# A change to a kernel

A Trainium2 kernel in raw Bass. Each change is traced through the code before it is run; then its result is given, and at the end why.

## The inputs

From the reference program:

~~~python
D_MODEL = 1024
BATCH = 1
SEQ = 256
DEPTH = 2
N_A_LAYERS = (DEPTH + 1) // 2
N_B_LAYERS = DEPTH // 2
N_DENSE = (DEPTH + 1) // 2
N_MOE = DEPTH // 2
MLA_HEADS = 8
QK_NOPE = 128
QK_ROPE = 64
V_HEAD = 128
Q_LORA = 384
KV_LORA = 256
ROPE_THETA = 10000.0
Q_BLOCK = 128
SWA_HEADS = 16
SWA_KV_HEADS = 2
SWA_HEAD_DIM = 64
WINDOW = 128
BLOCK = 128
REL_BUCKETS = 32
REL_MAX_DIST = 128
D_FF = 2816
N_EXPERTS = 8
TOP_K = 2
D_FF_EXPERT = 3584
EPS = 1e-6
NEG_INF = -1e30
kernel_name = "yoco_mla_swa_sink_t5_moe_trunk"
_drawn_inputs = setup_inputs
def setup_inputs(seed: int = 0) -> dict:
    key = jax.random.key(seed)
    ks = iter(jax.random.split(key, 40))
    f32 = jnp.float32
    def w(shape, fan_in):
        return jax.random.normal(next(ks), shape, f32) * (fan_in ** -0.5)
    def gain(shape):
        return 1.0 + 0.1 * jax.random.normal(next(ks), shape, f32)
    def small(shape, s=0.02):
        return s * jax.random.normal(next(ks), shape, f32)
    x = jax.random.normal(next(ks), (BATCH, SEQ, D_MODEL), f32)
    offset = jax.random.randint(next(ks), (BATCH, 1), 0, 1024, dtype=jnp.int32)
    positions = (offset + jnp.arange(SEQ, dtype=jnp.int32)[None, :]).astype(jnp.int32)
    kvw = SWA_KV_HEADS * SWA_HEAD_DIM
    return {
        "x": x,
        "positions": positions,
        "mla_w_in": w((N_A_LAYERS, D_MODEL, Q_LORA + KV_LORA + QK_ROPE), D_MODEL),
        "mla_g_q": gain((N_A_LAYERS, Q_LORA)),
        "mla_g_kv": gain((N_A_LAYERS, KV_LORA)),
        "mla_w_uq": w((N_A_LAYERS, Q_LORA, MLA_HEADS * (QK_NOPE + QK_ROPE)), Q_LORA),
        "mla_w_ukv": w((N_A_LAYERS, KV_LORA, MLA_HEADS * (QK_NOPE + V_HEAD)), KV_LORA),
        "mla_w_o": w((N_A_LAYERS, MLA_HEADS * V_HEAD, D_MODEL), MLA_HEADS * V_HEAD),
        "kv_g": gain((D_MODEL,)),
        "kv_w": w((D_MODEL, 2 * kvw), D_MODEL),
        "kv_b": small((2 * kvw,)),
        "swa_w_q": w((N_B_LAYERS, D_MODEL, SWA_HEADS * SWA_HEAD_DIM), D_MODEL),
        "swa_b_q": small((N_B_LAYERS, SWA_HEADS * SWA_HEAD_DIM)),
        "swa_sinks": small((N_B_LAYERS, SWA_HEADS), 0.5),
        "swa_w_o": w((N_B_LAYERS, SWA_HEADS * SWA_HEAD_DIM, D_MODEL), SWA_HEADS * SWA_HEAD_DIM),
        "swa_b_o": small((N_B_LAYERS, D_MODEL)),
        "rel_bias": small((REL_BUCKETS, SWA_HEADS), 0.5),
        "g_attn": gain((DEPTH, D_MODEL)),
        "g_ffn": gain((DEPTH, D_MODEL)),
        "ffn_w_gate": w((N_DENSE, D_MODEL, D_FF), D_MODEL),
        "ffn_w_up": w((N_DENSE, D_MODEL, D_FF), D_MODEL),
        "ffn_w_down": w((N_DENSE, D_FF, D_MODEL), D_FF),
        "moe_w_router": w((N_MOE, D_MODEL, N_EXPERTS), D_MODEL),
        "moe_w_gate": w((N_MOE, N_EXPERTS, D_MODEL, D_FF_EXPERT), D_MODEL),
        "moe_w_up": w((N_MOE, N_EXPERTS, D_MODEL, D_FF_EXPERT), D_MODEL),
        "moe_w_down": w((N_MOE, N_EXPERTS, D_FF_EXPERT, D_MODEL), D_FF_EXPERT),
        "g_final": gain((D_MODEL,)),
    }
def setup_inputs(seed=0):
    import zlib
    import numpy as np
    out = dict(_drawn_inputs(seed))
    spreads = {}
    factors = {'swa_b_q': 5.837, 'swa_sinks': 7.107}
    for name, (base, spread) in spreads.items():
        noise = np.random.default_rng([zlib.crc32(name.encode()), seed]).standard_normal(out[name].shape)
        drawn = base * np.exp(spread * noise) if base else spread * noise
        out[name] = __import__('jax').numpy.asarray(drawn.astype(out[name].dtype))
    for name, factor in factors.items():
        out[name] = (out[name] * factor).astype(out[name].dtype)
    return out
~~~

## The kernel

This version passes the check below. Parts that the changes do not touch are left out, as marked.

~~~python
from contextlib import ExitStack
import numpy as np
import concourse.bass as bass
from concourse import mybir
ALU = mybir.AluOpType
ACT = mybir.ActivationFunctionType
AX = mybir.AxisListType
F32 = mybir.dt.float32
F32R = mybir.dt.float32r
BF16 = mybir.dt.bfloat16
I32 = mybir.dt.int32
U32 = mybir.dt.uint32
P = 128
D = 1024
KD = D // P
S = 256
# ... lines 17 to 19 left out
MH, NOPE, ROPE, VH = 8, 128, 64, 128
# ... lines 21 to 23 left out
AH, KVH, HD = 16, 2, 64
G = AH // KVH
# ... lines 26 to 30 left out
FCH = (DFF + FC - 1) // FC
# ... lines 32 to 34 left out
TILES = HALF_F // P
GROUPS = ((0, 5), (5, 10), (10, TILES))
SLOTS = 96
# ... lines 38 to 44 left out
PIECE = HALF_F
LAPS = 16
FIRST_AT = 12
C_ID, C_TRI, C_ONE, C_MLA, C_WIN, C_IOTA = 0, 128, 256, 384, 768, 1024
# ... lines 49 to 81 left out
class Semaphores:
    def __init__(self, sem):
# ... lines 84 to 160 left out
        self.sq_ready = sem("sq_ready")
        self.bo_added = sem("bo_added")
        self.sscore_mm = sem("sscore_mm")
        self.ss_ready = sem("ss_ready")
# ... lines 165 to 168 left out
        self.spT_mm = sem("spT_mm")
        self.spT_ready = sem("spT_ready")
        self.spv_mm = sem("spv_mm")
        self.soT_ready = sem("soT_ready")
# ... lines 173 to 201 left out
def build(nc, x, positions, w_in, g_q, g_kv, w_uq, w_ukv, w_o, kv_g, kv_w, kv_b, swa_w_q, swa_b_q,
          swa_sinks, swa_w_o, swa_b_o, rel_bias, g_attn, g_ffn, f_gate, f_up, f_down, w_router,
          e_gate, e_up, e_down, g_final, consts, out):
    with ExitStack() as ctx:
# ... lines 206 to 212 left out
        ps = ctx.enter_context(nc.psum_tensor("ps", [P, 8, 512], F32))
# ... lines 214 to 229 left out
        sinks_h = sb("sinks_h", [P, AH])
        sinks = sb("sinks", [P, AH])
# ... lines 232 to 237 left out
        ident = cst[:, C_ID:C_ID + P]
# ... lines 239 to 241 left out
        def carve(n, pattern=None, **dims):
            v = arena[:, used[0]:used[0] + n]
            used[0] += n
            return v.rearrange(pattern, **dims) if pattern else v
        cq = carve(TT * QL, "p (t n) -> p t n", t=TT)
        ckv = carve(TT * KVL, "p (t n) -> p t n", t=TT)
        cqT = carve(3 * S, "p (k n) -> p k n", k=3)
        ckvT = carve(2 * S, "p (k n) -> p k n", k=2)
        qT = carve(MH * S, "p (k n) -> p k n", k=MH)
        qr = carve(TT * MH * ROPE, "p (t n) -> p t n", t=TT)
        qrT = carve(4 * S, "p (k n) -> p k n", k=4)
        krT = carve(S)
        kr = carve(TT * P, "p (t n) -> p t n", t=TT)
        probs = carve(MH * 3 * P, "p (k n) -> p k n", k=MH)
        pT = carve(2 * 3 * P, "p (k n) -> p k n", k=2)
        cosn = carve(TT * 2 * HALF, "p (t n) -> p t n", t=TT)
        ang = carve(6 * TT * HALF, "p (a t n) -> p a t n", a=6, t=TT)
        rtmp = carve(2 * MH * HALF, "p (a n) -> p a n", a=2)
        mstat = carve(MH * 8, "p (k n) -> p k n", k=MH)
        QK_BANK = (2, 3, 6, 7, 6, 7, 6, 7)
        kT = xn[:].rearrange("p t n -> p (t n)").rearrange("p (k n) -> p k n", k=MH)
        v_rows = xT[:].rearrange("p k n -> p (k n)").rearrange("p (t n) -> p t n", t=TT)
        oT = xT2
        used[0] = 2 * 6 * S
        fhhT_hi = over("fhhT_hi", [P, 6, S], "arena", 0)
        fhhT_lo = over("fhhT_lo", [P, 6, S], "arena", 6 * S)
        xT_hi = over("xT_hi", [P, KD, S], "xT", 0)
        xT_lo = over("xT_lo", [P, KD, S], "xT2", 0)
        w_hi = over("w_hi", [P, 2, SLOT // 2], "ring", 5 * SLOT)
        w_lo = over("w_lo", [P, 2, SLOT // 2], "ring", 6 * SLOT)
        fhh = carve(2 * FC, "p (a n) -> p a n", a=2)
        fsg = carve(2 * FC, "p (a n) -> p a n", a=2)
        BIAS0 = used[0]
        bias0 = carve(AH * P, "p (k n) -> p k n", k=AH)
        bias1 = carve(AH * S, "p (k n) -> p k n", k=AH)
        onehot = sb("onehot", [P, 2, 3, P], BF16)
        assert used[0] <= 12288
        posq_i = sb("posq_i", [P, S], I32)
        posq = sb("posq", [P, S])
        posk_i = sb("posk_i", [P, 96], I32)
        posk = sb("posk", [P, 96])
        tabs_h = sb("tabs_h", [P, 2, 64])
        tabs = sb("tabs", [P, 64])
        tab_parts = sb("tab_parts", [P, 3, 64], BF16)
        used[0] = 0
        SCATTER_BANK = (6, 7, 6, 7)
        SWO_BANK = (5, 3, 0, 1)
# ... lines 289 to 298 stand in the diff
        sstat = carve(8 * 2 * AH, "p (a b n) -> p a b n", a=8, b=2)
        soT = xT2
        bo_row = xn[:, 0, :]
        used[0] = 0
        sel = carve(TT * SLOTS, "p (t n) -> p t n", t=TT)
        selg = carve(TT * SLOTS, "p (t n) -> p t n", t=TT)
        sgt = carve(TT * P, "p (t n) -> p t n", t=TT)
        xgT = carve(KD * SLOTS, "p (k n) -> p k n", k=KD)
        hh = carve(HALF_F)
        sg = carve(2 * CH, "p (a n) -> p a n", a=2)
        hhT = carve(2 * TILES * SLOTS, "p (a j n) -> p a j n", a=2, j=TILES)
        ysb = carve(D)
        gfin = xT2[:].rearrange("p k n -> p (k n)")[:, 0:D]
        AHEAD = (LAPS, LAPS + 1)
        ahead = arena[:, 12288 - 2 * PIECE:12288].rearrange("p (a n) -> p a n", a=2)
        assert used[0] <= 12288 - 2 * PIECE
        BIAS_ROUNDS = S // 8
        def rows_of(w):
            return w.rearrange("(k p) n -> p k n", p=P)
        win, wuq, wukv, wo = (rows_of(w[0]) for w in (w_in, w_uq, w_ukv, w_o))
        fg, fu, fd = (rows_of(w[0]) for w in (f_gate, f_up, f_down))
        kvw, swq, swo = rows_of(kv_w), rows_of(swa_w_q[0]), rows_of(swa_w_o[0])
        stream = [
            ("win_q", win[:, :, 0:QL], KD, QL, s.latq_mm, 2),
            ("win_kv", win[:, :, QL:QL + KVL + ROPE], KD, KVL + ROPE, s.latkv_mm, 2),
            ("uq0", wuq[:, :, 0:768], 3, 768, s.qrope_mm, 2),
            ("uq1", wuq[:, :, 768:1536], 3, 768, s.qrope_mm, 4),
            ("ukv", wukv, 2, 2048, s.ukv_v_mm, 4),
            ("wo0", wo[:, :, 0:512], KD, 512, s.wo_mm, 4),
            ("wo1", wo[:, :, 512:1024], KD, 512, s.wo_mm, 4),
        ]
        def f_cols(c):
            return min(FC, DFF - c * FC)
        units = []
        for c in range(FCH):
            nk = SLOT // 2 // f_cols(c)
            for kind in "gu":
                units += [(kind, c, k0, nk, f_cols(c)) for k0 in range(0, KD, nk)]
            if c >= 1:
                units += [("d", c - 1, half, f_cols(c - 1) // P, 512) for half in range(2)]
        units.append(("d", FCH - 1, 0, f_cols(FCH - 1) // P, D))
        NU = len(units)
        def units_of(kind, c):
            return [q for q, u in enumerate(units) if u[0] == kind and u[1] == c]
        downs = [(c, t, half, units_of("d", c)[half]) for c in range(FCH - 1) for half in range(2) for t in range(TT)]
# ... lines 344 to 360 left out
        def ffn_piece(kind, c):
            name, n, last = "f%s%d" % (kind, c), f_cols(c), units_of(kind, c)[-1]
            if kind == "d":
                return (name, fd[:, 4 * c:4 * c + n // P, :], n // P, D, s.wlo_ready, last + 1)
            return (name, (fg if kind == "g" else fu)[:, :, c * FC:c * FC + n], KD, n, s.wlo_ready, last + 1)
# ... lines 366 to 396 left out
        pieces += [("d", half, part) for half in range(2) for part in range(8)]
# ... lines 398 to 413 left out
        def down_row(r):
            c0 = (place(2 * LAPS) + D * r) % (LAPS * PIECE)
            return whole[:, c0:c0 + D]
# ... lines 417 to 426 left out
        def hidden_T_place(part, c, t):
            j0 = 0 if c < FCH - 1 else 4
            return part[:, j0:j0 + f_cols(c) // P, t * P:(t + 1) * P]
        def hidden_T_rows(part, c):
            j0 = 0 if c < FCH - 1 else 4
            return part[:, j0:j0 + f_cols(c) // P, :]
        def hidden_T_bank(c, t):
            c0 = 0 if c < FCH - 1 else t * f_cols(c)
            return ps[:, 4, c0:c0 + f_cols(c)].rearrange("p (j n) -> p j n", n=P)
# ... lines 436 to 439 left out
        def _(sp):
# ... lines 441 to 462 left out
            def piece_of_expert(m, expert):
                kind, half, part = pieces[m]
                if kind == "d":
                    return ed[:, expert, half, part * PIECE:(part + 1) * PIECE]
                return (eg if kind == "g" else eu)[:, expert, part, half * HALF_F:(half + 1) * HALF_F]
            def room_for(i, m, first):
                if m < LAPS:
                    if not first:
# ... lines 471 to 485 left out
            def load_item(i, expert, first):
                for m in range(NP):
                    if first and m == 10:
                        sp.wait_ge(s.spT_mm, AH)
                        for n, ma in enumerate(AHEAD):
                            sp.dma_start(ahead[:, n, :], piece_of_expert(ma, expert)).then_inc(s.ahead_loaded, 16)
                    if first and m in AHEAD:
                        continue
                    room_for(i, m, first)
                    if pieces[m][0] != "d":
                        sp.dma_start(piece(m), piece_of_expert(m, expert)).then_inc(s.piece_landed[m % LAPS], 16)
                    elif m % 2 == 1:
                        _, half, part = pieces[m]
                        sp.dma_start(whole[:, place(m - 1):place(m - 1) + 2 * PIECE],
                                     ed[:, expert, half, (part - 1) * PIECE:(part + 1) * PIECE]).then_inc(s.piece_landed[(m - 1) % LAPS], 16)
# ... lines 501 to 513 left out
        def _(pool):
            more = [
# ... lines 516 to 518 left out
                (sinks_h[:], swa_sinks[0:1, :].to_broadcast([P, AH])),
# ... lines 520 to 539 left out
            for kk in range(4):
                c = slice(AH * kk, AH * kk + AH)
# ... lines 542 to 561 left out
        def _(act):
# ... lines 563 to 569 left out
            act.copy(vecT[:], ps[:, 0, 0:V_N]).then_inc(s.vecT_ready, 1)
# ... lines 571 to 579 left out
            for u in range(8):
                if u == 2:
# ... lines 582 to 585 left out
                    act.copy(krT, ps[:, 1, 0:S]).then_inc(s.krT_ready, 1)
                act.wait_ge(s.qk_mm, u + 1)
                dst = qT if u < 4 else kT
                act.copy(dst[:, 2 * (u % 4):2 * (u % 4) + 2, :], ps[:, QK_BANK[u], :].rearrange("p (k n) -> p k n", k=2)).then_inc(s.qk_ready, 1)
            for n in range(4):
                t, half = n // 2, n % 2
                act.wait_ge(s.ukv_v_mm, n + 1)
                act.copy(v_rows[:, t, half * 512:(half + 1) * 512], ps[:, n, :]).then_inc(s.v_ready, 1)
            for i in range(MH + 1):
# ... lines 595 to 601 left out
                if i >= 1:
# ... lines 603 to 605 left out
                    act.copy(pT[:, (i - 1) % 2, :], ps[:, 4 + (i - 1) % 2, 0:3 * P]).then_inc(s.pT_ready, 1)
            def w_hi_part(q):
                w, hi, _ = unit_of_weights(q)
                weights_here(act, "f%s%d" % units[q][:2])
                if q >= 2:
                    act.wait_ge(*used_up(q - 2))
                act.copy(hi, w).then_inc(s.whi_ready, 1)
            w_hi_part(0)
            w_hi_part(1)
            for t in range(TT):
                act.wait_ge(s.h_attn0, 2 * t + 2)
                squares(t)
                for b in range(2):
                    act.wait_ge(s.xg_ready, 2 * t + b + 1)
                    act.copy(xT_hi[:, 4 * b:4 * b + 4, t * P:(t + 1) * P], x_gained(t, b)).then_inc(s.xhi_ready, 1)
            for q in range(2, NU + 2):
                if q < NU:
                    w_hi_part(q)
                kind, c = units[q - 2][:2]
                if kind == "g" and q - 2 == units_of("g", c)[-1]:
                    n = f_cols(c)
                    act.wait_ge(*used_up(q - 2))
                    if c >= 1:
                        act.wait_ge(s.fhh_ready, 2 * c)
                    for t in range(TT):
                        act.activation(fsg[:, t, 0:n], ps[:, 2 * t, 0:n], ACT.Silu).then_inc(s.fsg_ready, 1)
                for c, t in rows_T_of(q - 2):
                    act.wait_ge(s.ftr_mm, both_or(c, t))
                    if 1 <= c < FCH - 1:
                        act.wait_ge(*used_up(units_of("d", c - 1)[-1]))
                    act.copy(hidden_T_place(fhhT_hi, c, t), hidden_T_bank(c, t)).then_inc(s.fhhT_hi_ready, 1)
            for t in range(TT):
                act.wait_ge(s.fh_added, 4 * FCH - 2 * (TT - 1 - t))
                squares(t)
            act.wait_ge(s.kT_mm, 2)
            act.activation(skT, ps[:, 4, 0:S], ACT.Identity, bias=gcol(V_KVB, 0)).then_inc(s.kT_ready, 1)
            for t in range(TT):
                act.wait_ge(s.sv_mm, t + 1)
                act.copy(sv[:, t, :], ps[:, 7 if t == 0 else 5, 0:P]).then_inc(s.sv_ready, 1)
            def sq_evac(u):
                act.wait_ge(s.sq_mm, u + 1)
                for j in range(2):
                    g = 2 * u + j
                    act.activation(sqT[:, g, :], ps[:, Q_BANK[u], j * S:(j + 1) * S], ACT.Identity, bias=gcol(V_BQ, g)).then_inc(s.sq_ready, 1)
            def sexp(i):
                act.wait_ge(s.snegmax_ready, i // 4 + 1)
                if i % 4 == 0:
                    act.activation(sstat[:, 3, :, i:i + 4], sstat[:, 2, :, i:i + 4], ACT.Exp).then_inc(s.esink_ready, 1)
                act.activation(bias0[:, i, :], bias0[:, i, :], ACT.Exp, bias=sstat[:, 1, 0, i:i + 1],
# ... lines 655 to 692 stand in the diff
            act.wait_ge(s.gate_arg, 1)
            act.activation(rt[:, :, 49:50], rt[:, :, 48:49], ACT.Exp).then_inc(s.gate_exp, 1)
            def silu_part(i, n, narrow):
                c, a = n % 4, n % 2
                act.wait_ge(s.gu_mm, i * 8 + (n + 2))
                act.wait_ge(s.hh_ready, i * 8 + max(n - 1, 0) + 1)
                if narrow:
                    act.activation(sg[0:NARROW, a, :], ps[64:64 + NARROW, c, 0:CH], ACT.Silu).then_inc(s.sg_ready, 2)
                    return
                q = 64 * (c % 2)
                act.activation(sg[0:64, a, :], ps[q:q + 64, 4 + c // 2, 0:CH], ACT.Silu).then_inc(s.sg_ready, 1)
                act.activation(sg[64:SLOTS, a, :], ps[SLOTS:P, c, 0:CH], ACT.Silu).then_inc(s.sg_ready, 1)
            def hhT_evac(i, half, n, narrow):
                act.wait_ge(s.tr_mm, i * 6 + (3 * half + n + 2))
                m = NARROW if narrow else SLOTS
                j0, j1 = GROUPS[n]
                src = ps[:, T_BANK[half][n], 0:(j1 - j0) * SLOTS].rearrange("p (j n) -> p j n", j=j1 - j0)
                act.copy(hhT[:, half, j0:j1, 0:m], src[:, :, 0:m]).then_inc(s.hhT_ready, 1)
            act.sem_inc(s.sg_ready, 1)
            act.sem_inc(s.hhT_ready, 1)
            act.sem_inc(s.y_ready_a, 1)
            act.sem_inc(s.sgt_ready, 1)
            act.wait_ge(s.gath_mm, 2)
            act.copy(xgT[:, 4:8, :].rearrange("p k n -> p (k n)"), ps[:, GATHER_BANK + 1, 0:4 * SLOTS]).then_inc(s.xgT_ready_a, 2)
            act.wait_ge(s.counts_ready, 1)
            items = act.value_load(n_items[0:1, 0:1], min_val=NE, max_val=ITEMS_MAX)
            def act_item(i, narrow):
                act.wait_ge(s.sgt_mm, i + 2)
                act.copy(sgt[0:SLOTS].rearrange("p t n -> p (t n)"), ps[0:SLOTS, 7, 0:S]).then_inc(s.sgt_ready, 1)
                for half in range(2):
                    for c in range(4):
                        silu_part(i, 4 * half + c, narrow)
                    for n in range(3):
                        hhT_evac(i, half, n, narrow)
                act.wait_ge(s.gath_mm, i + 3)
                act.copy(xgT[:, 4:8, :].rearrange("p k n -> p (k n)"), ps[:, GATHER_BANK + 1, 0:4 * SLOTS]).then_inc(s.xgT_ready_a, 1)
                act.wait_ge(s.down_mm, i * (2 * TILES) + (2 * TILES + 1))
                if narrow:
                    act.copy(ysb[0:NARROW, 0:512], ps[0:NARROW, DOWN_BANK, :]).then_inc(s.y_ready_a, 1)
                    return
                act.copy(ysb[NARROW:SLOTS, 512:1024], ps[SLOTS:P, DOWN_BANK, :]).then_inc(s.act_chain, 1)
                act.copy(ysb[0:SLOTS, 0:512], ps[0:SLOTS, DOWN_BANK, :]).then_inc(s.y_ready_a, 1)
            with act.Fori(0, items) as i:
                many = act.value_load(wide[0:1, bass.ds(i, 1)], min_val=0, max_val=1)
                with act.If(many > 0):
                    act_item(i, False)
# ... lines 739 to 749 left out
        def _(pe):
            def rows_to_T(n, t, off):
                pe.wait_ge(s.xn_ready, 2 * n + t + 1)
                for k in range(KD):
                    mm = pe.transpose(ps[:, off + 2 * t + k // 4, (k % 4) * P:(k % 4 + 1) * P], xn[:, t, k * P:(k + 1) * P], ident)
# ... lines 755 to 757 left out
            pe.transpose(ps[:, 0, 0:V_N], vecs[:], ident[0:V_N, 0:V_N]).then_inc(s.vecT_mm, 1)
# ... lines 759 to 771 left out
            for k in range(3):
                for t in range(TT):
                    mm = pe.transpose(ps[:, k // 2, (k % 2) * S + t * P:(k % 2) * S + (t + 1) * P],
                                      cq[:, t, k * P:(k + 1) * P], ident)
            mm.then_inc(s.cT_mm, 1)
            pe.wait_ge(s.cqT_ready, 3)
            for half in range(2):
                if half == 1:
                    pe.wait_ge(s.ckv_ready, 2)
                    for k in range(2):
                        for t in range(TT):
                            mm = pe.transpose(ps[:, 0, k * S + t * P:k * S + (t + 1) * P], ckv[:, t, k * P:(k + 1) * P], ident)
                    mm.then_inc(s.cT_mm, 1)
                    pe.wait_ge(s.krope_ready, 2)
                    for t in range(TT):
                        mm = pe.transpose(ps[:, 1, t * P:(t + 1) * P], kr[:, t, :], ident)
# ... lines 788 to 817 left out
            for k in range(4):
                for t in range(TT):
                    mm = pe.transpose(ps[:, 4 + k // 2, (k % 2) * S + t * P:(k % 2) * S + (t + 1) * P],
                                      qr[:, t, k * P:(k + 1) * P], ident)
# ... lines 822 to 829 left out
            def scores(i):
                b, part = i % 4, 64 * (i % 2)
# ... lines 832 to 835 left out
                for t, c0, n in ((0, 0, P), (1, P, 2 * P)):
                    pe.matmul(ps[:, b, c0:c0 + n], qT[:, i, t * P:(t + 1) * P], kT[:, i, 0:n], start=True, stop=False)
                    mm = pe.matmul(ps[:, b, c0:c0 + n], qrT[part:part + 64, i // 2, t * P:(t + 1) * P], krT[part:part + 64, 0:n],
                                   start=False, stop=True)
                mm.then_inc(s.score_mm, 1)
            def probs_T(i):
# ... lines 842 to 844 left out
                for b in range(3):
                    mm = pe.transpose(ps[:, 4 + i % 2, b * P:(b + 1) * P], probs[:, i, b * P:(b + 1) * P], ident)
                mm.then_inc(s.pT_mm, 1)
            def pv(i):
# ... lines 849 to 852 left out
                v0, v1 = (v_rows[:, t, i * VH:(i + 1) * VH] for t in range(TT))
                pe.matmul(o[:, 0:P], v0, pT[:, i % 2, 0:P], start=True, stop=True)
                pe.matmul(o[:, P:S], v0, pT[:, i % 2, P:S], start=True, stop=False)
                pe.matmul(o[:, P:S], v1, pT[:, i % 2, S:3 * P], start=False, stop=True).then_inc(s.pv_mm, 1)
# ... lines 857 to 880 left out
            def ffn_passes(out, lhs, rhs_hi, rhs_lo, nk, first, last, t):
                c = slice(t * P, (t + 1) * P)
                for k in range(nk):
                    pe.matmul(out, lhs[0][:, k, c], rhs_hi[:, k, :], start=(first and k == 0), stop=False)
                    pe.matmul(out, lhs[1][:, k, c], rhs_hi[:, k, :], start=False, stop=False)
                yield
                for k in range(nk):
                    mm = pe.matmul(out, lhs[0][:, k, c], rhs_lo[:, k, :], start=False, stop=(last and k == nk - 1))
# ... lines 889 to 926 left out
            def ffn_T(c, t):
# ... lines 928 to 932 left out
                for j in range(f_cols(c) // P):
                    mm = pe.transpose(bank[:, j, :], fhh[:, t, j * P:(j + 1) * P], ident)
# ... lines 935 to 950 left out
            for t in range(TT):
                if t == 1:
                    rows_to_T(1, 1, 4)
                    pe.wait_ge(s.xT_ready, 8)
                for q in range(2):
                    p_ = gu_passes(q, t)
                    next(p_)
                    mm = next(p_)
                    if t == 1:
                        mm.then_inc(s.fgu_mm, 1)
            bias_round(bias_round_of(1))
            for q in range(2, NU):
                (d_unit if units[q][0] == "d" else gu_unit)(q)
                for c, t in rows_T_of(q):
                    ffn_T(c, t)
            rows_to_T(2, 0, 0)
            weights_here(pe, "kvw")
            pe.wait_ge(s.biasrows_loaded, 16 * 12)
            w = w_of("kvw")
            for t in range(TT):
                if t == 1:
                    rows_to_T(2, 1, 0)
                pe.wait_ge(s.xT_ready, 10 + 4 * t)
                for k in range(KD):
                    mm = pe.matmul(ps[:, 4, t * P:(t + 1) * P], w[:, k, 0:P], xT2[:, k, t * P:(t + 1) * P], start=(k == 0), stop=(k == KD - 1))
                mm.then_inc(s.kT_mm, 1)
                b = 7 if t == 0 else 5
                for k in range(KD):
                    pe.matmul(ps[:, b, 0:P], xT2[:, k, t * P:(t + 1) * P], w[:, k, P:2 * P], start=(k == 0), stop=False)
                pe.matmul(ps[:, b, 0:P], cst[0:1, C_ONE:C_ONE + P], kvb_row[0:1, :], start=False, stop=True).then_inc(s.sv_mm, 1)
            pe.wait_ge(s.xT_ready, 16)
            weights_here(pe, "wq0")
            weights_here(pe, "wq1")
            wq = [w_of("wq0"), w_of("wq1")]
            def sq_products(u):
                if u == 1:
                    pe.wait_ge(s.sv_ready, 2)
                if u >= 2:
                    pe.wait_ge(s.sq_ready, 2 * u)
                for j in range(2):
                    g = 2 * u + j
                    for k in range(KD):
                        for v in range(KVH):
                            c0 = (v * G + g) * HD
                            mm = pe.matmul(ps[v * HD:(v + 1) * HD, Q_BANK[u], j * S:(j + 1) * S], wq[k // 4][:, k % 4, c0:c0 + HD],
# ... lines 996 to 1037 stand in the diff
                for k in tiles:
                    mm = pe.matmul(ps[:, SWO_BANK[n], :], soT[:, k, t * P:(t + 1) * P], w[:, k, :],
                                   start=(first and k == tiles[0]), stop=(last and k == tiles[-1]))
                if last:
                    mm.then_inc(s.swo_mm, 1)
            sq_products(0)
            sq_products(1)
            pe.wait_ge(s.kT_ready, 1)
# ... lines 1046 to 1074 stand in the diff
                if t == 1:
                    rows_to_T(3, 1, 4)
                pe.wait_ge(s.xT_ready, 18 + 2 * t)
                for k in range(KD):
                    mm = pe.matmul(ps[:, 2, t * NE:(t + 1) * NE], xT[:, k, t * P:(t + 1) * P], wr[:, k, :], start=(k == 0), stop=(k == KD - 1))
                mm.then_inc(s.router_mm, 1)
            pe.wait_ge(s.route_mask, 1)
            tri, ones = cst[:, C_TRI:C_TRI + P], cst[:, C_ONE:C_ONE + P]
            m0, m1 = rt[:, 0, 8:16], rt[:, 1, 8:16]
            pe.matmul(ps[:, 1, 0:8], tri, m0, start=True, stop=True)
            pe.matmul(ps[:, 1, 8:16], ones, m0, start=True, stop=False)
            pe.matmul(ps[:, 1, 8:16], tri, m1, start=False, stop=True)
            pe.matmul(ps[:, 1, 16:24], ones, m0, start=True, stop=False)
            pe.matmul(ps[:, 1, 16:24], ones, m1, start=False, stop=True).then_inc(s.route_cum_mm, 1)
            def gather():
                for k in range(KD):
                    for t in range(TT):
                        mm = pe.matmul(ps[:, GATHER_BANK + k // 4, (k % 4) * SLOTS:(k % 4 + 1) * SLOTS], xn[:, t, k * P:(k + 1) * P], sel[:, t, :],
                                       start=(t == 0), stop=(t == TT - 1))
                mm.then_inc(s.gath_mm, 1)
            def wide_step(bank, slots, left, right, first, last):
                thirds = [slots[:, 32 * j:32 * j + 32] for j in range(3)]
                for j in range(3):
                    pe.matmul(ps[32 * j:32 * j + 32, bank, :], thirds[j], left, start=first, stop=last)
                pe.matmul(ps[SLOTS:P, bank, :], thirds[2], right, start=first, stop=last)
                for j, cols in ((0, 0), (1, 0), (0, LASTQ), (1, LASTQ)):
                    q = 32 * j + cols // 4
                    mm = pe.matmul(ps[q:q + 32, bank + 1, 0:LASTQ], thirds[j], right[:, cols:cols + LASTQ], start=first, stop=last)
                return mm
            def wide_products(i, half, k, lhs, wg, wu):
                thirds = [lhs[:, 32 * j:32 * j + 32] for j in range(3)]
                first, last = k == 0, k == KD - 1
                def gates_of(c):
                    for e in range(2):
                        for j in range(2):
                            q = 64 * e + 32 * j
                            pe.matmul(ps[q:q + 32, 4 + c // 2, 0:CH], thirds[j], wg[:, (c + e) * CH:(c + e + 1) * CH], start=first, stop=last)
                def ups_of(c):
                    for j in range(3):
                        pe.matmul(ps[32 * j:32 * j + 32, c, 0:CH], thirds[j], wu[:, c * CH:(c + 1) * CH], start=first, stop=last)
                    mm = pe.matmul(ps[SLOTS:P, c, 0:CH], thirds[2], wg[:, c * CH:(c + 1) * CH], start=first, stop=last)
                    if last:
                        mm.then_inc(s.gu_mm, 1)
                    return mm
                for c in (0, 2):
                    if first and half == 1:
# ... lines 1121 to 1159 left out
            def scatter_T(i):
                pe.wait_ge(s.selg_ready, i * 2 + 3)
                pe.wait_ge(s.h_added, i * 4 + 5)
                pe.transpose(ps[0:SLOTS, 7, 0:P], selg[:, 0, :], ident)
                pe.transpose(ps[0:SLOTS, 7, P:2 * P], selg[:, 1, :], ident).then_inc(s.sgt_mm, 1)
            def hidden_T(i, half, n, narrow):
# ... lines 1166 to 1172 left out
                for j in range(j0, j1):
                    m = NARROW if narrow and j > j0 else SLOTS
                    c0 = (j - j0) * SLOTS
                    mm = pe.transpose(ps[:, T_BANK[half][n], c0:c0 + m], hh[0:m, :].rearrange("m (p j) -> m j p", j=TILES)[:, j, :], ident[0:m, 0:m])
                mm.then_inc(s.tr_mm, 1)
            def down(i, half, j, narrow):
# ... lines 1179 to 1187 left out
                first, last = r == 0, r == 2 * TILES - 1
                if narrow:
                    lhs = hhT[:, half, j, 0:NARROW]
                    pe.matmul(ps[0:NARROW, DOWN_BANK, :], lhs, w[:, 0:512], start=first, stop=last)
                    mm = pe.matmul(ps[64:64 + NARROW, DOWN_BANK + 1, :], lhs, w[:, 512:1024], start=first, stop=last)
                else:
                    mm = wide_step(DOWN_BANK, hhT[:, half, j, :], w[:, 0:512], w[:, 512:1024], first, last)
# ... lines 1195 to 1231 left out
        def _(dve):
# ... lines 1233 to 1355 left out
            by_h = [tabs_h[:, n, :].rearrange("p (k v g) -> p k v g", k=4, v=KVH) for n in range(2)]
            dve.tensor_tensor(tabs[:].rearrange("p (k g v) -> p k v g", k=4, v=KVH), by_h[0], by_h[1], ALU.subtract).then_inc(s.table_step, 1)
# ... lines 1358 to 1363 left out
            link(dve.tensor_copy(sinks[:].rearrange("p (g v) -> p v g", v=KVH), sinks_h[:].rearrange("p (v g) -> p v g", v=KVH)))
# ... lines 1365 to 1376 left out
            def evac_xT_split(t):
# ... lines 1378 to 1382 left out
                for b in range(2):
                    part = (slice(None), slice(4 * b, 4 * b + 4), slice(t * P, (t + 1) * P))
                    dve.wait_ge(s.xg_ready, 2 * t + b + 1)
                    dve.wait_ge(s.xhi_ready, 2 * t + b + 1)
                    dve.tensor_tensor(xT_lo[part], x_gained(t, b), xT_hi[part].bitcast(F32), ALU.subtract).then_inc(s.xT_ready, 1)
# ... lines 1388 to 1403 left out
            def bias_out(r):
                dve.wait_ge(s.bias_mm, r + 1)
                for dst, c0, nj, m, n in ((bias1, 0, 2, C_WIN, S), (bias0, 128, 1, C_WIN + P, P)):
                    src = ps[:, 7, c0:c0 + nj * 64].rearrange("p (j k h) -> p j k h", j=nj, k=4)
                    mask = cst[:, m:m + n].rearrange("p (k j) -> p j k", k=4)[:, nj * r:nj * r + nj, :]
                    o = dst.rearrange("p h (k j) -> p j k h", k=4)[:, nj * r:nj * r + nj]
                    dve.tensor_tensor(o, src, mask.unsqueeze(3).to_broadcast([P, nj, 4, AH]), ALU.add).then_inc(s.bias_ready, 1)
# ... lines 1411 to 1416 left out
            def hidden_rows(c):
                dve.wait_ge(*used_up(units_of("u", c)[-1]))
                for t in range(TT):
                    ffn_hidden(c, t)
            def hidden_T_lo(c, t):
                dve.wait_ge(s.fhhT_hi_ready, both_or(c, t))
                dve.tensor_tensor(hidden_T_place(fhhT_lo, c, t), hidden_T_bank(c, t),
                                  hidden_T_place(fhhT_hi, c, t).bitcast(F32), ALU.subtract).then_inc(s.fhhT_lo_ready, 1)
            def ffn_add(n):
                c, t, half, _ = downs[n]
                dve.wait_ge(s.fdown_mm, n + 1)
                hv = h[:, t, half * 512:(half + 1) * 512]
                before = [m for m in range(n) if downs[m][1:3] == (t, half)]
                if before:
                    dve.wait_ge(s.fh_added, before[-1] + 1)
                dve.tensor_tensor(hv, hv, ps[:, 5 + n % 2, :], ALU.add).then_inc(s.fh_added, 1)
            for q in range(1, NU):
                if q >= 2:
                    w_lo_part(q)
                if bias_round_of(q) is not None:
                    onehots(bias_round_of(q))
                for c, t in rows_T_of(q - 2):
                    hidden_T_lo(c, t)
                c = units[q - 2][1] if q >= 2 and units[q - 2][0] == "u" and units[q - 1][0] != "u" else None
                if c == FCH - 1:
                    hidden_rows(c)
                if bias_round_of(q - 1) is not None:
                    bias_out(bias_round_of(q - 1))
                for n, d in enumerate(downs):
                    if d[3] == q - 1:
                        ffn_add(n)
                if c is not None and c < FCH - 1:
                    hidden_rows(c)
            bias_out(bias_round_of(NU - 1))
            n0 = 4 * (FCH - 1)
            ffn_add(n0)
            ffn_add(n0 + 1)
            norm_rows(0)
            ffn_add(n0 + 2)
            ffn_add(n0 + 3)
            evac_xT(2, 0, 0, xT2, V_KVG)
            evac_xT(2, 0, 0, xT, V_GA1)
            norm_rows(1)
            evac_xT(2, 1, 0, xT2, V_KVG)
            evac_xT(2, 1, 0, xT, V_GA1)
# ... lines 1462 to 1468 stand in the diff
                                             op0=ALU.mult, op1=ALU.add).then_inc(s.ss_ready, 1)
                c = slice(4 * q, 4 * q + 4)
                dve.wait_ge(s.ss_ready, 8 * q + 8)
                dve.tensor_reduce(sstat[:, 0, 0, c], bias0[:, c, :], AX.X, ALU.max)
                link(dve.tensor_reduce(sstat[:, 0, 1, c], bias1[:, c, :], AX.X, ALU.max))
                sk = sinks[:, c].unsqueeze(1).to_broadcast([P, 2, 4])
                link(dve.tensor_tensor(sstat[:, 5, :, c], sstat[:, 0, :, c], sk, ALU.max))
                link(dve.tensor_tensor(sstat[:, 2, :, c], sk, sstat[:, 5, :, c], ALU.subtract))
                dve.tensor_scalar(sstat[:, 1, :, c], sstat[:, 5, :, c], -1.0, None, ALU.mult).then_inc(s.snegmax_ready, 1)
            def swa_norm(q):
                c = slice(4 * q, 4 * q + 4)
                dve.wait_ge(s.sexp_ready, 8 * q + 8)
                dve.wait_ge(s.esink_ready, q + 1)
                link(dve.tensor_tensor(sstat[:, 6, :, c], sstat[:, 4, :, c], sstat[:, 3, :, c], ALU.add))
                link(dve.reciprocal(sstat[:, 7, :, c], sstat[:, 6, :, c]))
                for i in range(4 * q, 4 * q + 4):
                    dve.tensor_scalar(bias0[:, i, :], bias0[:, i, :], sstat[:, 7, 0, i:i + 1], None, ALU.mult).then_inc(s.sp_ready, 1)
                    dve.tensor_scalar(bias1[:, i, :], bias1[:, i, :], sstat[:, 7, 1, i:i + 1], None, ALU.mult).then_inc(s.sp_ready, 1)
            swa_scores(0)
            swa_norm(0)
            swa_scores(1)
            swa_norm(1)
            swa_scores(2)
            swa_scores(3)
            swa_norm(2)
            swa_norm(3)
            dve.wait_ge(s.bo_added, 2)
            dve.wait_ge(s.rel_loaded, 16 * 10)
            add_out(0, s.swo_mm, s.h_attn1, SWO_BANK)
            add_out(1, s.swo_mm, s.h_attn1, SWO_BANK)
            norm_rows(0, grow)
            add_out(2, s.swo_mm, s.h_attn1, SWO_BANK)
            evac_xT(3, 0, 4, xT, None)
            add_out(3, s.swo_mm, s.h_attn1, SWO_BANK)
            norm_rows(1, grow)
            dve.memset(ysb[:], 0.0).then_inc(s.y_last, 1)
            dve.memset(sgt[:], 0.0).then_inc(s.y_last, 1)
            dve.memset(hh[:], 0.0).then_inc(s.y_last, 1)
            dve.memset(slots[:, :, ITEMS_MAX:ITEMS_MAX + 1], -1.0).then_inc(s.y_last, 1)
            dve.memset(gates[:, :, ITEMS_MAX:ITEMS_MAX + 1], 0.0).then_inc(s.y_last, 1)
            evac_xT(3, 1, 4, xT, None)
            lg, mask, top, idx = (rt[:, :, 8 * n:8 * n + 8] for n in range(4))
            o1, o2, z, g1 = (rt[:, :, 8 * n:8 * n + 8] for n in range(4, 8))
            e8 = cst[:, C_E8:C_E8 + NE].unsqueeze(1).to_broadcast([P, TT, NE])
            dve.wait_ge(s.router_mm, 2)
# ... lines 1514 to 1615 left out
~~~

## The check

Each version is built for the chip and then run in the instruction-level simulator with its race detector on. The run must end, and the outputs must be finite and agree with the reference within bounds. A version can fail by a data race, a semaphore race, a deadlock, NaN or inf, wrong values, a read of memory that it has not written, or a refusal by the build. The simulator fills memory that was never written with NaN and refuses most reads of bytes that still belong to an earlier tile.

## Change 1, to the kernel above

~~~diff
--- before.py
+++ after.py
@@ -289,10 +289,13 @@
         T_BANK = ((6, 7, 6), (0, 1, 2))
         GATHER_BANK, DOWN_BANK = 4, 6
         Q_BANK = (0, 5, 5, 5)
+        SCORE_BANK, SOUT_BANK = (2, 3, 4, 7), 6
+        def head_at(n):
+            return 4 * (n // 4) + (0, 2, 1, 3)[n % 4]
         sqT = carve(G * S, "p (k n) -> p k n", k=G)
         skT = carve(S)
         sv = carve(TT * P, "p (t n) -> p t n", t=TT)
-        spT = carve(2 * 3 * P, "p (k n) -> p k n", k=2)
+        spT = carve(4 * 3 * P, "p (k n) -> p k n", k=4)
         grow = carve(D)
         assert used[0] <= BIAS0
         used[0] = BIAS0 + AH * 3 * P
@@ -655,38 +658,44 @@
                                accum_out=sstat[:, 4, 0, i:i + 1]).then_inc(s.sexp_ready, 1)
                 act.activation(bias1[:, i, :], bias1[:, i, :], ACT.Exp, bias=sstat[:, 1, 1, i:i + 1],
                                accum_out=sstat[:, 4, 1, i:i + 1]).then_inc(s.sexp_ready, 1)
-            def spT_evac(i):
-                act.wait_ge(s.spT_mm, i + 1)
-                if i >= 2:
-                    act.wait_ge(s.spv_mm, i - 1)
-                act.copy(spT[:, i % 2, :], ps[:, i % 2, 0:3 * P]).then_inc(s.spT_ready, 1)
-            def swa_out(i):
-                g, v = i // 2, i % 2
-                part = 64 * (g % 2)
-                act.wait_ge(s.spv_mm, i + 1)
-                act.copy(soT[part:part + 64, 4 * v + g // 2, :], ps[part:part + 64, 6 + i % 2, 0:S]).then_inc(s.soT_ready, 1)
+            def spT_evac(n):
+                act.wait_ge(s.spT_mm, n + 1)
+                if n >= 4:
+                    act.wait_ge(s.spv_mm, n // 2 - 1)
+                act.copy(spT[:, n % 4, :], ps[:, n % 2, 0:3 * P]).then_inc(s.spT_ready, 1)
+            def swa_out(p):
+                v = p % 2
+                act.wait_ge(s.spv_mm, p + 1)
+                act.copy(soT[:, 4 * v + p // 2, :], ps[:, SOUT_BANK, 0:S]).then_inc(s.soT_ready, 1)
             sq_evac(0)
             sq_evac(1)
             def quad_exp(q):
                 for j in range(4):
                     sexp(4 * q + j)
-            def quad_out(q, pending, last):
-                for i in range(4 * q, 4 * q + 4):
-                    spT_evac(i)
-                    if i > 4 * q or pending:
-                        swa_out(i - 1)
-                if last:
-                    swa_out(4 * q + 3)
             quad_exp(0)
             sq_evac(2)
-            quad_out(0, False, False)
+            for n in range(4):
+                spT_evac(n)
+            swa_out(0)
             quad_exp(1)
             sq_evac(3)
-            quad_out(1, True, True)
+            spT_evac(4)
+            spT_evac(5)
+            swa_out(1)
+            spT_evac(6)
+            spT_evac(7)
+            swa_out(2)
+            swa_out(3)
             quad_exp(2)
-            quad_out(2, False, True)
+            for n in range(8, 12):
+                spT_evac(n)
+            swa_out(4)
+            swa_out(5)
             quad_exp(3)
-            quad_out(3, False, True)
+            for n in range(12, 16):
+                spT_evac(n)
+            swa_out(6)
+            swa_out(7)
             for t in range(TT):
                 act.wait_ge(s.h_attn1, 2 * t + 2)
                 squares(t)
@@ -996,42 +1005,39 @@
                                            xT[:, k, :], start=(k == 0), stop=(k == KD - 1))
                 mm.then_inc(s.sq_mm, 1)
             def sscores(i):
-                g, v = i // 2, i % 2
-                if i % 4 == 0:
-                    pe.wait_ge(s.sq_ready, i // 2 + 2)
-                if i >= 3:
+                pe.wait_ge(s.sq_ready, 2 * (i // 4) + 2)
+                if i >= 4:
                     pe.wait_ge(s.ss_ready, 2 * (i - 2))
-                b, part = 2 + i % 3, 64 * v
+                g = i // 2
                 for t, c0, n in ((0, 0, P), (1, P, 2 * P)):
-                    mm = pe.matmul(ps[:, b, c0:c0 + n], sqT[part:part + 64, g, t * P:(t + 1) * P], skT[part:part + 64, 0:n],
-                                   start=True, stop=True)
-                mm.then_inc(s.sscore_mm, 1)
-            def sprobs_T(i):
+                    for v in range(KVH):
+                        part = 64 * v
+                        mm = pe.matmul(ps[:, SCORE_BANK[(i + v) % 4], c0:c0 + n], sqT[part:part + 64, g, t * P:(t + 1) * P],
+                                       skT[part:part + 64, 0:n], start=True, stop=True)
+                        if t == 1:
+                            mm.then_inc(s.sscore_mm, 1)
+            def sprobs_T(n):
+                i = head_at(n)
                 pe.wait_ge(s.sp_ready, 2 * i + 2)
-                if i >= 2:
-                    pe.wait_ge(s.spT_ready, i - 1)
-                pe.transpose(ps[:, i % 2, 0:P], bias0[:, i, :], ident)
-                pe.transpose(ps[:, i % 2, P:2 * P], bias1[:, i, 0:P], ident)
-                pe.transpose(ps[:, i % 2, 2 * P:3 * P], bias1[:, i, P:2 * P], ident).then_inc(s.spT_mm, 1)
-            def spv(i):
-                g, v = i // 2, i % 2
-                pe.wait_ge(s.spT_ready, i + 1)
-                if i >= 2:
-                    pe.wait_ge(s.soT_ready, i - 1)
-                part = 64 * (g % 2)
-                o = ps[part:part + 64, 6 + i % 2, :]
+                if n >= 2:
+                    pe.wait_ge(s.spT_ready, n - 1)
+                pe.transpose(ps[:, n % 2, 0:P], bias0[:, i, :], ident)
+                pe.transpose(ps[:, n % 2, P:2 * P], bias1[:, i, 0:P], ident)
+                pe.transpose(ps[:, n % 2, 2 * P:3 * P], bias1[:, i, P:2 * P], ident).then_inc(s.spT_mm, 1)
+            def spv(p):
+                pe.wait_ge(s.spT_ready, 2 * p + 2)
+                if p >= 1:
+                    pe.wait_ge(s.soT_ready, p)
+                v = p % 2
+                o = ps[:, SOUT_BANK, 0:S]
                 v0, v1 = (sv[:, t, v * HD:(v + 1) * HD] for t in range(TT))
-                pe.matmul(o[:, 0:P], v0, spT[:, i % 2, 0:P], start=True, stop=True)
-                pe.matmul(o[:, P:S], v0, spT[:, i % 2, P:S], start=True, stop=False)
-                pe.matmul(o[:, P:S], v1, spT[:, i % 2, S:3 * P], start=False, stop=True).then_inc(s.spv_mm, 1)
+                for w, c0, p0, first, last in ((v0, 0, 0, True, True), (v0, P, P, True, False), (v1, P, 2 * P, False, True)):
+                    for j in range(2):
+                        mm = pe.matmul(o[64 * j:64 * j + 64, c0:c0 + P], w, spT[:, (2 * p + j) % 4, p0:p0 + P], start=first, stop=last)
+                mm.then_inc(s.spv_mm, 1)
             def quad_scores(q):
-                for i in range(4 * q, 4 * q + 4):
-                    sscores(i)
-            def quad_out(q, pending):
-                for i in range(4 * q, 4 * q + 4):
-                    sprobs_T(i)
-                    if i > 4 * q or pending:
-                        spv(i - 1)
+                sscores(4 * q)
+                sscores(4 * q + 2)
             def swo_product(n, tiles, first, last):
                 t, half = n // 2, n % 2
                 w = w_of("swo%d" % half)
@@ -1046,29 +1052,48 @@
             quad_scores(0)
             sq_products(2)
             quad_scores(1)
-            quad_out(0, False)
+            for n in range(4):
+                sprobs_T(n)
+            spv(0)
             sq_products(3)
             quad_scores(2)
-            quad_out(1, True)
-            spv(7)
+            sprobs_T(4)
+            sprobs_T(5)
+            spv(1)
+            sprobs_T(6)
+            sprobs_T(7)
+            spv(2)
             quad_scores(3)
+            spv(3)
             weights_here(pe, "swo0")
             weights_here(pe, "swo1")
+            pe.wait_ge(s.sq_ready, 2 * 4)
+            pe.wait_ge(s.soT_ready, 4)
+            swo_product(0, (0, 4, 1, 5), True, False)
+            sprobs_T(8)
+            sprobs_T(9)
+            pe.wait_ge(s.ss_ready, 2 * AH)
+            swo_product(1, (0, 4), True, False)
+            sprobs_T(10)
+            sprobs_T(11)
+            spv(4)
+            swo_product(1, (1, 5), False, False)
+            spv(5)
+            sprobs_T(12)
+            sprobs_T(13)
+            pe.wait_ge(s.soT_ready, 6)
+            swo_product(0, (2, 6), False, False)
+            sprobs_T(14)
+            sprobs_T(15)
+            swo_product(1, (2, 6), False, False)
+            spv(6)
+            swo_product(2, (0, 4), True, False)
+            spv(7)
+            swo_product(2, (1, 5), False, False)
             pe.wait_ge(s.soT_ready, 8)
-            pe.wait_ge(s.sq_ready, 2 * 4)
-            swo_product(0, (0, 4, 1, 5), True, False)
-            quad_out(2, False)
-            spv(11)
-            pe.wait_ge(s.ss_ready, 2 * AH)
-            pe.wait_ge(s.soT_ready, 12)
-            swo_product(0, (2, 6), False, False)
-            swo_product(1, (0, 4, 1, 5, 2, 6), True, False)
-            quad_out(3, False)
-            spv(AH - 1)
-            pe.wait_ge(s.soT_ready, AH)
             swo_product(0, (3, 7), False, True)
             swo_product(1, (3, 7), False, True)
-            swo_product(2, range(KD), True, True)
+            swo_product(2, (2, 6, 3, 7), False, True)
             rows_to_T(3, 0, 4)
             swo_product(3, range(KD), True, True)
             for t in range(TT):
@@ -1462,7 +1487,7 @@
             def swa_scores(q):
                 for i in range(4 * q, 4 * q + 4):
                     dve.wait_ge(s.sscore_mm, i + 1)
-                    b = 2 + i % 3
+                    b = SCORE_BANK[i % 4]
                     dve.scalar_tensor_tensor(out=bias0[:, i, :], in0=ps[:, b, 0:P], scalar=SWA_SCALE, in1=bias0[:, i, :],
                                              op0=ALU.mult, op1=ALU.add).then_inc(s.ss_ready, 1)
                     dve.scalar_tensor_tensor(out=bias1[:, i, :], in0=ps[:, b, P:3 * P], scalar=SWA_SCALE, in1=bias1[:, i, :],
~~~

### Trace

1. Hunks in order.
 - 289: adds `SCORE_BANK = (2, 3, 4, 7)`, `SOUT_BANK = 6`, `head_at`. `spT` grows from 2 to 4 slots of 384 floats, and `grow` moves behind it.
 - 655 (ACT): `spT_evac` counts in `head_at` order with 4 slots. `swa_out` works per pair, on bank 6 into a full 128-partition `soT` tile. The quads are reordered.
 - 996 (PE): `sscores` does two heads together over four banks. `sprobs_T` takes position n, banks 0 and 1. `spv` works per pair, bank 6.
 - 1046 (PE): new schedule, with the `swo_product` calls split finely over `SWO_BANK = (5, 3, 0, 1)`.
 - 1462 (DVE): the score bank becomes `SCORE_BANK[i % 4]`.

2. Space. `sqT` 2048 + `skT` 256 + `sv` 256 + `spT` 1536 + `grow` 1024 = 5120 floats. `BIAS0` is 2·6·256 = 3072 plus `fhh` and `fsg` at 2·FC each. `fd[:, 4 * c:...]` makes FC 512, so `BIAS0` is 5120. `assert used[0] <= BIAS0` holds with equality: 20480 bytes on both sides.

3. Does the moved `grow` meet an owner it did not meet before? It was 3328..4352 and becomes 4096..5120, which is `fsg`. Its load is left out. The old place already covered row t=1 of `fhh`, so a load ordered after the last reads of that row also follows the DVE reads of `fsg` that produce it. `spT` at 2560..4096 covers old `fhhT_lo` and `fhh`; its first write waits for `spT_mm`, after every FFN transpose and product on PE. Closed on printed lines.

4. Head mapping. `head_at` gives 0, 2, 1, 3, 4, 6, 5, 7, and so on. Pair p=0 holds heads 0, 2 (v=0, g=0, 1); p=1 holds 1, 3 (v=1); p=4 holds 8, 10; p=7 holds 13, 15. So `v = p % 2`, and column tile j is g%2. The target `4 * v + p // 2` gives tiles 0, 4, 1, 5, 2, 6, 3, 7, which equals the old `4 * v + g // 2`. Values agree.

5. Scores. `sscores(0)` writes banks 2 and 3, `sscores(2)` banks 4 and 7. The two K=64 row tiles go to different banks, so the Trainium skill's ban on different row tiles in one bank at once is kept. Bank 4 was freed by `kT_ready`, bank 7 by `sv_ready` 2 in `sq_products(1)`. `sscores(4)` waits for `ss_ready` 4, heads 0 and 1 both read; `sscores(14)` waits for 24, heads 0..11, which frees banks 4 and 7. Increments come v=0 then v=1 at t==1, so head i sees i+1. The q waits: i=4 needs 4, i=8 needs 6, i=12 needs 8, as `sq_evac` supplies. Closed.

6. `spT` slots. `spT_evac(4)` and `(5)` wait for `spv_mm` 1, so pair 0 has freed slots 0 and 1. `(6)` and `(7)` wait for 2. `(14)` and `(15)` wait for 6, pair 5, slots 2 and 3. Closed.

7. `spv` in bank 6. Each column tile has its own quadrants: start on columns 0..127, start on 128..255, then accumulate on 128..255. A second start clears bits, not data, so columns 0..127 survive. `spv(p)` waits for `soT_ready` p, so `swa_out(p-1)` has read bank 6. Closed.

8. Deadlock. First quad: PE issues T(0..3), needing `spT_ready` up to 2; ACT evacuates 0..3 with no `spv` wait, and `spv(0)` follows. Middle: ACT `spT_evac(6)` comes after `swa_out(1)`, which needs `spv(1)`; PE issues `spv(1)` before T(6). PE `spv(2)` needs `soT_ready` 2, already due. Last: `quad_exp(3)` comes after `swa_out(5)`, which needs `spv(5)`, and PE issues that before T(12). `spT_evac(14)` needs `spv_mm` 6, already issued. No cycle.

9. Output products by bank. `swo_product(0, ...)`, bank 5: `pe.wait_ge(s.sq_ready, 2 * 4)` frees it, and `soT_ready` 4 covers tiles 0, 4, 1, 5. `swo_product(1, (0, 4), ...)`, bank 3: `pe.wait_ge(s.ss_ready, 2 * AH)` frees it. `swo_product(2, (0, 4), True, False)` goes to `SWO_BANK[2]`, bank 0. Who last used bank 0?

10. `sprobs_T(14)` writes `ps[:, 14 % 2, ...]`, bank 0, and ACT reads it in `spT_evac(14)`: `act.copy(spT[:, n % 4, :], ps[:, n % 2, 0:3 * P]).then_inc(s.spT_ready, 1)`. That is the 15th increment. PE's waits from there to the bank 0 product:
 - `sprobs_T(15)`: `spT_ready` n - 1 = 14;
 - `swo_product(1, (2, 6), ...)`: the printed body has no wait;
 - `spv(6)`: `spT_ready` 2·6 + 2 = 14 and `soT_ready` 6;
 - `swo_product(2, (0, 4), True, False)`: no wait.
 
 Fourteen increments mean n = 0..13 are evacuated. Nothing here demands the fifteenth.

11. Could another chain order it? `soT_ready` 6 comes from `swa_out(5)`, which precedes `quad_exp(3)` and `spT_evac(12)` on ACT. `sp_ready` 32 orders DVE before T(15), not the ACT copy of n=14. The wait that would cover it is in `spv(7)`, `spT_ready` 16, issued only after this product. In the old code `swo_product(2, range(KD), True, True)` stood after `pe.wait_ge(s.soT_ready, AH)`, after all evacuations; that wait is gone from before this product.

12. So PE writes all 512 columns of bank 0 while ACT's read of its columns 0..383 for n=14 is unordered. The Trainium skill on PSUM says that two engines on one bank and quadrant at once collide, and that the hardware does not arbitrate. It is also a plain write-after-read hazard: `spT[:, 2, :]` may receive product data.

13. Remaining places. `swo_product(3, ...)` in bank 1 comes after `spv(7)`, so `spT_evac(15)` is done. `swo_product(2, (2, 6, 3, 7), False, True)` follows `soT_ready` 8. SP's load of `ahead` waits for `spT_mm` 16, after the last reads of `bias1` and, through `sp_ready` 32, of `sstat`. These close.

14. Weighing. Layout, mapping, score rotation and progress all hold. The one fault is bank 0: ACT's read for position 14 and PE's start of product 2 have no ordering edge, whatever the schedule. The forecast is that the race detector reports a data race on PSUM there, ahead of any wrong value.

Verdict before the run: it fails with a data race (chance of passing: 4 in 100).

### Result

The version failed with a data race.

~~~text
PsumBankConflict: PSUM bank conflict (core 0): Activation READ(ps) and the earlier PE WRITE(ps) both use PSUM bank 0, partitions 0-31, and nothing orders them: the earlier instruction is PE instruction #1742 and engine Activation is only synchronized with PE instructions through #1730.
Prior Instruction I-3754 :  PE Matmult out=[dt.float32@ps_set:[[4096, 128], [1, 512]]] in=[dt.float32@ring_set+12288:[[28672, 128], [1, 512]], dt.float32@xT2_set+128:[[2048, 128], [1, 128]]] start_tensor_calc=True stop_tensor_calc=False tile_size=(128, 128) tile_position=(0, 0) 
Current Instruction I-1378 : ACT TensorCopy wait:S[spv_mm]>=6 out=[dt.float32@arena_set+3328:[[12288, 128], [1, 384]]] in=[dt.float32@ps_set:[[4096, 128], [1, 384]]]  update:S[spT_ready]++1
~~~

## Trying a fix

Steps 9 to 12 found it. PE #1742 is the first matmul of `swo_product(2, (0, 4), True, False)`; the ACT copy to `arena_set+3328` with `spv_mm` at least 6 is `spT_evac(14)`. PE must wait for its increment, `spT_ready` 15, before bank 0 is restarted.

~~~diff
--- before.py
+++ after.py
@@ -1088,4 +1088,5 @@
             swo_product(1, (2, 6), False, False)
             spv(6)
+            pe.wait_ge(s.spT_ready, 15)
             swo_product(2, (0, 4), True, False)
             spv(7)
~~~

Count 15 means the copy for n=14 has read bank 0. That copy needs `spT_mm` 15 and `spv_mm` 6, both from PE work already issued, so no cycle arises. Bank 1 is covered by the wait for 16 in `spv(7)`, and banks 3 and 5 by their own waits. The remaining risk is a second fault in a left-out line or one that this conflict hid. Chance of passing: 91 in 100.

The patched version passed the check.

The run confirms that a wait for `spT_ready` 15 orders the bank 0 copy before the product, and no further fault appeared; the patched version was not run on a chip. The patch cures the fault with the exact count. Moving `spv(7)` ahead of the product would also order it, through its waits for `spT_ready` 16 and `soT_ready` 7; that order was not run.

## Why change 1 failed

The deciding rule is the check's: two engines' accesses to one PSUM bank and the same 32-partition quadrant must be ordered. The Trainium skill on PSUM agrees, since such accesses collide at the same time and the hardware does not arbitrate. Before the change, `pe.wait_ge(s.soT_ready, AH)` stood before product 2 and covered every evacuation. A chip could collide, or copy product data into `spT`; how often was not measured.

The trace in hindsight. The forecast was right. Steps 9 and 10 decided it, and both hold. Recounting steps 4 to 8 and 11 gives the same heads, slots and semaphore values.

Step 3 is false in "Closed on printed lines": the load of `grow` is left out, as the step itself says, so the ordering of the new place 4096..5120 rested on an unseen wait. The patched version, which adds only one wait on PE, settles that doubt for the simulator, along with the space equality, the head mapping, the score banks and the absence of a deadlock.

To carry over. When a matmul group is moved earlier into a PSUM bank that another engine still evacuates, count the semaphore value that marks that bank's last read. Check that, before the first write, PE has waited for at least that value, or for some other event that is ordered after the read. A wait in a later call does not help.
